# A change to a kernel

A Trainium2 kernel in Tile. Each change is traced through the code before it is run; then its result is given, and at the end why.

## The inputs

From the reference program:

~~~python
D_MODEL = 1024
BATCH = 1
SEQ = 1024
DEPTH = 1
DEC_BATCH = 8
DEC_SEQ = 4
PAST_LEN = 2048
PAGE_SIZE = 128
N_HEADS = 8
N_KV_HEADS = 2
HEAD_DIM = 64
GQA_GROUP = N_HEADS // N_KV_HEADS
ATTN_WIDTH = N_HEADS * HEAD_DIM
KV_WIDTH = N_KV_HEADS * HEAD_DIM
WINDOW = 128
CHUNK = 128
N_GATE_GROUPS = 4
GMLP_WIDTH = D_MODEL - ATTN_WIDTH
GROUP_CH = GMLP_WIDTH // N_GATE_GROUPS
PROJ_WIDTH = ATTN_WIDTH + 2 * KV_WIDTH + 2 * GMLP_WIDTH
D_FF = 2816
RMS_EPS = 1e-6
FFN_RESIDUAL = 0.5
kernel_name = "hymba_gmlp_swa_sink_macaron_step"
_first_inputs = setup_inputs
_narrow_inputs = setup_inputs
~~~

The reference program's inputs, by name, type and shape:

~~~text
x_prompt: float32 [1, 1024, 1024]
x_sample: float32 [8, 4, 1024]
cache_k: float32 [1, 8, 128, 2, 64]
cache_v: float32 [1, 8, 128, 2, 64]
ffn1_norm: float32 [1, 1024]
ffn1_w_gate: float32 [1, 1024, 2816]
ffn1_w_up: float32 [1, 1024, 2816]
ffn1_w_down: float32 [1, 2816, 1024]
mix_norm: float32 [1, 1024]
w_in: float32 [1, 1024, 1792]
attn_sinks: float32 [1, 8]
gmlp_v_norm: float32 [1, 4, 128]
gmlp_w_spatial: float32 [1, 4, 128, 128]
gmlp_b_spatial: float32 [1, 4, 128]
attn_out_norm: float32 [1, 512]
gmlp_out_norm: float32 [1, 512]
w_out: float32 [1, 1024, 1024]
ffn2_norm: float32 [1, 1024]
ffn2_w_gate: float32 [1, 1024, 2816]
ffn2_w_up: float32 [1, 1024, 2816]
ffn2_w_down: float32 [1, 2816, 1024]
final_norm: float32 [1024]
~~~

## The kernel

This version passes the check below. Parts that the changes do not touch are left out, as marked.

~~~python
from collections import deque
from contextlib import ExitStack
import numpy as np
import concourse.bass as bass
import concourse.tile as tile
from concourse import bacc, mybir
from concourse.bass_utils import run_bass_kernel_spmd
from concourse.masks import make_identity
F32 = mybir.dt.float32
F32R = mybir.dt.float32r
BF16 = mybir.dt.bfloat16
I32 = mybir.dt.int32
AF = mybir.ActivationFunctionType
ALU = mybir.AluOpType
AX = mybir.AxisListType
PSUM = bass.MemoryType.PSUM
D = 1024
NF = 22
NP = 11
NT = 1056
H = 528
PC = 264
T = [H, H]
T0 = [0, H]
HPIECES = [[(h, 0, PC), (h, PC, PC)] for h in range(2)]
DOUBLES = [list(range(p, min(p + 2, NP))) for p in range(0, NP, 2)]
NEG = 1.0e30
RATE = [0.5, 0.67, 0.7, 0.5]
ON_POOL = {0: (), 1: (), 2: (1, 4, 6)}
STEPS = [(1, 5, 0, 2), (1, 0, 1, 1), (1, 1, 1, 1)]
LAT = {"rstd": 9.0, "gate": 14.7, "qk": 12.5, "pt": 5.0, "gelu": 7.2, "squares": 7.6, "sample": 12, "burst": 6.5, "keys": 9.6, "norm": 6.5, "factors": 10}
GELU_A = 0.044715 ** 0.5
GELU_C = 0.7978845608028654
def build(nc, tc, ctx, A):
    dbl = ctx.enter_context(tc.tile_pool(name="dbl", bufs=30))
    gp = ctx.enter_context(tc.tile_pool(name="g", bufs=4))
    wp = ctx.enter_context(tc.tile_pool(name="w", bufs=8))
    cp = ctx.enter_context(tc.tile_pool(name="c", bufs=1))
    tp = ctx.enter_context(tc.tile_pool(name="tmp", bufs=9))
    sp = ctx.enter_context(tc.tile_pool(name="small", bufs=4))
    dram = ctx.enter_context(tc.tile_pool(name="dram", bufs=1, space=bass.MemoryType.DRAM))
    psum = ctx.enter_context(ExitStack())
    def psum_pool(banks):
        nonlocal ps
        psum.close()
        ps = psum.enter_context(tc.tile_pool(name=f"ps{banks}", bufs=8 // banks, space=PSUM, reuse_waits="tile"))
    ps = None
    psum_pool(1)
    V, S, G, PE = nc.vector, nc.scalar, nc.gpsimd, nc.tensor
    load = nc.sync.dma_start
    def dtile(nm, shape=(128, 2, H), dt=F32):
        return dbl.tile(list(shape), dt, tag="d", name=nm)
    def gtile(nm, shape=(128, 2, H)):
        return gp.tile(list(shape), F32, tag="g", name=nm)
    def tmp(nm, dt=F32):
        return tp.tile([128, H], dt, tag="tmp", name=nm)
    def pst(nm):
        return ps.tile([128, 512], F32, tag="ps", name=nm)
    def pst2(nm):
        t = ps.tile([128, 2, 512], F32, tag="ps", name=nm)
        return t[:, :, :PC]
    def halves(x):
        return x.rearrange("p (j n) -> p j n", j=2)
    def small(nm, n=4, p=128):
        return sp.tile([p, n], F32, tag=f"s_{nm}", name=nm, bufs=1 if nm[0] == "s" else 2 if nm[0] == "g" else 3)
    class Quad:
        def __init__(self, nm, n, dt=F32, t=None):
            self.t = t or [dtile(f"{nm}{i}", dt=dt) for i in range(n // 2)]
        def __call__(self, k, o, n):
            return self.t[k // 2][:, k % 2, o:o + n]
    ones = cp.tile([128, 128], F32, name="ones")
    V.memset(ones, 1.0)
    ident = cp.tile([128, 128], F32, name="ident")
    make_identity(nc, ident[:])
    gains = cp.tile([128, 44], F32, name="gains")
    rst = cp.tile([128, NT], F32, name="rst")
    def raw_load(src, n=1024):
        raw = wp.tile([128, 1024], F32, tag="raw", name="raw", bufs=6)
        load(raw[:, :n], src)
        return raw
    def wtile(nm, shape=(128, 2, 512)):
        return wp.tile(list(shape), F32R, tag="w", name=nm)
    def wload(src, lo_on=None):
        raw = raw_load(src)
        hi, lo = wtile("whi", (128, 1024)), wtile("wlo", (128, 1024))
        S.copy(hi, raw)
        (lo_on or V).tensor_sub(lo, raw, hi.bitcast(F32))
        return hi, lo
    def wsplit(src):
        w = wtile("wb")
        S.copy(w[:, 0], src)
        V.tensor_sub(w[:, 1], src, w[:, 0].bitcast(F32))
        return w
    def mm3(p, n, w, xh, xl, ks, o, wcol=lambda k: k * 128):
        last = 3 * len(ks) - 1
        for i, k in enumerate(ks):
            for j, (a, b) in enumerate(((0, xh), (0, xl), (1, xh))):
                c = wcol(k)
                PE.matmul(p[:, :n], lhsT=w[a][:, c:c + 128], rhs=b(k, o, n), start=(3 * i + j == 0), stop=(3 * i + j == last))
    def tiny_rsqrt(a, n):
        b, c = small("gr", 5)[:, :n], small("gt", 5)[:, :n]
        V.tensor_scalar(c.bitcast(I32), a.bitcast(I32), 1, None, op0=ALU.arith_shift_right)
# ... lines 103 to 109 left out
        V.scalar_tensor_tensor(a, c, 5.0, b, op0=ALU.add, op1=ALU.mult)
    def busy(n):
        pw = pst("warm")
        for _ in range(n):
            PE.matmul(pw[:, :128], lhsT=ones, rhs=ones, start=True, stop=True)
    def rstd(acc, o, n, mul, eps, put, last=None):
        full, rest = n // 128, n % 128
        nj = full + (rest > 0)
        p = pst("pn")
        terms = [acc] if last is None else [acc, last]
        for t, a in enumerate(terms):
            for j in range(nj):
                m = min(128, n - j * 128)
                PE.matmul(p[:m, j:j + 1], lhsT=a[:, o + j * 128:o + j * 128 + m], rhs=ones[:, 0:1], start=(t == 0 and (j == 0 or last is None)),
                          stop=(t == len(terms) - 1), skip_group_check=last is not None)
            if last is not None:
                busy(7 if t else 4)
        v = small("gv", 5)
        if rest:
            V.memset(v, 1.0)
            V.tensor_scalar(v[:rest, full:nj], p[:rest, full:nj], mul, eps, op0=ALU.mult, op1=ALU.add)
        V.tensor_scalar(v[:, :full], p[:, :full], mul, eps, op0=ALU.mult, op1=ALU.add)
        tiny_rsqrt(v[:, :nj], nj)
        yield 0.3, LAT["rstd"]
        p = pst("pr")
        for j in range(nj):
            m = min(128, n - j * 128)
            if j == 4:
                put(p, o)
                p = pst("pr2")
            PE.matmul(p[:, j % 4 * 128:j % 4 * 128 + m], lhsT=v[:m, j:j + 1].to_broadcast([m, 128]), rhs=ident[:m, :m], start=True, stop=True)
        put(p[:, :n] if nj <= 4 else p[:, :rest], o if nj <= 4 else o + 512)
        yield 1.0, 1
    def squares(acc, x, o, n, first, add=None, on=None):
        s = acc[:, o:o + n] if first else tmp("sq")[:, :n]
        if on is None:
            S.activation(s, x, AF.Square)
        else:
            on.tensor_mul(s, x, x)
        if not first:
            (add or G).tensor_add(acc[:, o:o + n], acc[:, o:o + n], s)
    class Prep:
        def __init__(self, X, g0, plan):
            self.X, self.g0, self.plan = X, g0, plan
            self.hi, self.lo, self.acc = [None] * 2, [None] * 2, [None] * 2
            self.units, self.wait, self.gen, self.known = [0, 0], [[], []], [None] * 2, [False] * 2
        def split(self, h, k):
            n = T[h]
            if self.hi[h] is None:
                self.hi[h] = Quad(f"xh{h}", 8, F32R)
                self.lo[h] = Quad(f"xl{h}", 8, F32R)
            x, hi = self.X[h](k, 0, n), self.hi[h](k, 0, n)
            g = gains[:, self.g0 + k:self.g0 + k + 1]
            i = S.activation(hi, x, AF.Copy, scale=g)
            V.scalar_tensor_tensor(self.lo[h](k, 0, n), x, g, hi.bitcast(F32), op0=ALU.mult, op1=ALU.subtract)
            return i
        def square(self, h, k, add=None, on=None):
            first = self.acc[h] is None
            if first:
                self.acc[h] = tmp("acc")
            squares(self.acc[h], self.X[h](k, 0, T[h]), 0, T[h], first, add, on)
        def chunk(self, h, k):
            self.split(h, k)
            self.square(h, k)
        def evac(self, h, fn):
            self.units[h] += 1
            self.wait[h].append(fn)
            for hh in self.plan.get(sum(self.units), ()):
                self.step(hh)
            for hh in range(2):
                if self.known[hh]:
                    for f in self.wait[hh]:
                        f()
                    self.wait[hh] = []
        def step(self, h):
            if self.gen[h] is None:
                self.gen[h] = self.factors(h)
            next(self.gen[h])
        def factors(self, h):
            def put(p, o):
                t = T0[h] + o
                S.copy(rst[:, t:t + p.shape[-1]], p)
            g = rstd(self.acc[h], 0, T[h], 1.0 / D, 1e-6, put)
            yield next(g)
            y = next(g)
            self.known[h] = True
            yield y
    def rs(h, o, n):
        return rst[:, T0[h] + o:T0[h] + o + n]
    class Blocks:
        def __init__(self, src, parts=None):
            self.w, self.src, self.s = {}, src, None
            if parts is None:
                self.r1, self.r2 = raw_load(src[:, :1024]), raw_load(src[:, 1024:])
            else:
                self.r1, self.r2 = (wp.tile([128, 1024], F32, tag="raw", name="raw", bufs=6) for _ in range(2))
                self.load(*parts)
        def load(self, *parts):
            for q in parts:
                load((self.r1, self.r2)[q // 2][:, q % 2 * 512:q % 2 * 512 + 512], self.src[:, q * 512:(q + 1) * 512])
        def plain(self, *which):
            for k in which:
                self.w[k] = wsplit(self.blocks()[k])
            return self.w
        def sums(self):
            b = self.blocks()
            for dst, x in (("22", "21"), ("21", "11"), ("11", "22"), ("12", "11")):
                V.tensor_add(b[dst], b[dst], b[x])
            return {"s1": b["22"], "s3": b["21"], "s2": b["11"], "s4": b["12"]}
        def __getitem__(self, nm):
            if nm not in self.w:
                if nm[0] == "s" and self.s is None:
                    self.s = self.sums()
                self.w[nm] = wsplit(self.s[nm] if nm[0] == "s" else self.blocks()[{"a": "11"}.get(nm, nm)])
            return self.w[nm]
        def blocks(self):
            return {"22": self.r1[:, :512], "11": self.r1[:, 512:], "21": self.r2[:, :512], "12": self.r2[:, 512:]}
    def operands(X, g0):
        b = {(i, j): [X[j].t[2 * i + kk] for kk in range(2)] for i in range(2) for j in range(2)}
        out = {}
        def norm(i, j):
            for kk in range(2):
                for c in range(2):
                    x, k = b[i, j][kk][:, c], 4 * i + 2 * kk + c
                    V.scalar_tensor_tensor(x, x, gains[:, g0 + k:g0 + k + 1], rs(j, 0, H), op0=ALU.mult, op1=ALU.mult)
        def split(nm, src):
            out[nm] = []
            for kk in range(2):
                hi, lo = dtile("th", dt=F32R), dtile("tl", dt=F32R)
                S.copy(hi, src[kk])
                V.tensor_sub(lo, src[kk], hi.bitcast(F32))
                out[nm].append((hi, lo))
        def each(f):
            for kk in range(2):
                f(kk)
        b11, b12, b21, b22 = b[0, 0], b[0, 1], b[1, 0], b[1, 1]
        def build(nm):
            if nm == "a":
                norm(0, 0)
            elif nm == "s1":
                norm(0, 1)
                each(lambda kk: V.tensor_sub(b11[kk], b11[kk], b12[kk]))
            elif nm == "s2":
                norm(1, 1)
                each(lambda kk: V.scalar_tensor_tensor(b11[kk], b11[kk], -1.0, b22[kk], op0=ALU.mult, op1=ALU.subtract))
            elif nm == "s3":
                each(lambda kk: V.tensor_sub(b12[kk], b22[kk], b12[kk]))
            elif nm == "12":
                norm(1, 0)
            elif nm == "22":
                each(lambda kk: V.scalar_tensor_tensor(b21[kk], b11[kk], -1.0, b21[kk], op0=ALU.mult, op1=ALU.subtract))
            split(nm, {"a": b11, "s1": b11, "s2": b11, "s3": b12, "s4": b22, "12": b21, "22": b21}[nm])
        return out, build
    ORDER = ["a", "s2", "s3", "s1", "s4", "22", "12"]
    SUMS = [3, 4, 6, 7, 8, 10, 12, 14, 15, 16, 18]
    PLAIN = {"22": 0, "a": 512, "12": 1536}
    def ffn(X, P, wgu, wd, residual, first, done, tail):
        ht = {nm: dram.tile([128, NP, H], F32, name=f"ht_{nm}") for nm in ORDER}
        ws = {nm: dram.tile([128, NP, 512], F32, name=f"ws_{nm}") for nm in ("s1", "s2", "s3", "s4")}
        def put_away(p, ga, gb):
            b11, b12, b21, b22 = ga[:, 1], ga[:, 0], gb[:, 1], gb[:, 0]
            m1, m2, t4 = tmp("m1"), tmp("m2"), tmp("t4")
            V.tensor_sub(m1, b11, b12)
            V.tensor_add(m2, b22, m1)
            V.tensor_sub(t4, m2, b21)
            V.tensor_sub(b12, b22, b12)
            for nm, x in (("a", b11), ("s4", b22), ("12", b21), ("s1", m1), ("s2", m2), ("22", t4), ("s3", b12)):
                load(ht[nm][:, p, :], x)
        plan = deque((nm, q) for nm in ORDER for q in DOUBLES)
        loaded, have = deque(), deque()
        rest = deque((h, i) for j in (0, 2) for h in (1, 0) for i in (j, j + 1))
        def fetch(n):
            for nm, q in [plan.popleft() for _ in range(min(n, len(plan)))]:
                n, p0 = len(q), q[0]
                raw, t = wp.tile([128, 1024], F32, tag="raw", name="raw", bufs=6), dtile("ht")
                src = ws[nm][:, p0:p0 + n, :] if nm in ws else wd[p0:p0 + n, :, PLAIN[nm]:PLAIN[nm] + 512].rearrange("p k n -> k p n")
                tc.keep_in_program_order(load(t[:, :n], ht[nm][:, p0:p0 + n, :]))
                tc.keep_in_program_order(load(raw[:, :n * 512].rearrange("p (a n) -> p a n", a=n), src))
                loaded.append((n, raw, t))
        def split(n):
            for n, raw, t in [loaded.popleft() for _ in range(min(n, len(loaded)))]:
                th, tl = dtile("hh", dt=F32R), dtile("hl", dt=F32R)
                if tail and not plan and len(loaded) < 2:
                    wh, wl = (gp.tile([128, 1024], F32R, tag="g", name=x) for x in ("whg", "wlg"))
                else:
                    wh, wl = wtile("whi", (128, 1024)), wtile("wlo", (128, 1024))
                S.copy(wh[:, :n * 512], raw[:, :n * 512])
                V.tensor_sub(wl[:, :n * 512], raw[:, :n * 512], wh[:, :n * 512].bitcast(F32))
                S.copy(th[:, :n], t[:, :n])
                V.tensor_sub(tl[:, :n], t[:, :n], th[:, :n].bitcast(F32))
                have.append([((wh, th, i), (wh, tl, i), (wl, th, i)) for i in range(n)])
        def reload():
            if rest:
                h, i = rest.popleft()
                if type(X[h]) is Quad:
                    X[h] = [None] * 4
                X[h][i] = dtile(f"x{h}{i}")
                tc.keep_in_program_order(load(X[h][i], residual(i, h)))
        def sum_down(p):
            for nm, x in Blocks(wd[p]).sums().items():
                load(ws[nm][:, p, :], x)
        ga, gb = gtile("ga"), gtile("gb")
        raws = [dtile(f"raw_up{i}") for i in range(2)]
        def products(stage, w, h):
            tiles = [(row, j, pst("pg")) for row in range(2) for j in range(2)]
            for k in range(8):
                for half in P.plan.get((stage, k), ()):
                    P.step(half)
                for row, j, p in tiles:
                    wk, c = w[f"{row + 1}{k // 4 + 1}"], k % 4 * 128
                    for i, (a, b) in enumerate(((0, P.hi), (0, P.lo), (1, P.hi))):
                        PE.matmul(p[:, :PC], lhsT=wk[:, a, c:c + 128], rhs=b[h](k, j * PC, PC), start=(k == 0 and i == 0), stop=(k == 7 and i == 2))
            for row, j, p in tiles:
                S.copy(((ga, gb) if stage % 2 == 0 else raws)[row][:, h, j * PC:(j + 1) * PC], p[:, :PC])
        for h in range(2):
            for i in range(2):
                products(2 * h + i, first[i], h)
        psum_pool(2)
        def finish_pair0():
            r = rst.rearrange("p (h n) -> p h n", h=2)
            for g, u in zip((ga, gb), raws):
                V.tensor_mul(g, g, r)
                S.activation(g, g, AF.Silu)
                V.tensor_mul(g, g, r)
                V.tensor_mul(g, g, u)
            return ga, gb
        B, build = operands(X, P.g0)
        units = [(p, m) for p in range(1, NP) for m in range(2)]
        W, st = {}, {}
        def prepare(n):
            if n < len(units):
                W[n] = Blocks(wgu[units[n]])
                for nm in ("a", "12", "22", "s2", "s1", "s3", "s4"):
                    W[n][nm]
        def mm(ps_, n, nm, start):
            w, b = W[n][nm], B[nm]
            for j in range(2):
                for kk in range(4):
                    for i, (a, c) in enumerate(((0, 0), (0, 1), (1, 0))):
                        PE.matmul(ps_[:, j], lhsT=w[:, a, kk * 128:(kk + 1) * 128], rhs=b[kk // 2][c][:, kk % 2, j * PC:(j + 1) * PC],
                                  start=(start and kk == 0 and i == 0), stop=(kk == 3 and i == 2), skip_group_check=True)
        def keep(nm, p):
            t = tmp(nm)
            S.copy(halves(t), p)
            return t
        def begin(n):
            if n < len(units):
                st[n] = pst2("pa")
                mm(st[n], n, "a", True)
        G_ = {1: (gtile("ga"), gtile("gb"))}
        def first_two():
            ga, gb = G_[1]
            for n in range(2):
                W[n] = Blocks(wgu[units[n]])
            a, c, b, t = [None] * 2, [None] * 2, [None] * 2, {}
            def both(nm, ps_, start):
                build(nm)
                for n in range(2):
                    if start:
                        ps_[n] = pst2("pa")
                    mm(ps_[n], n, nm, start)
            def save(nm, dst):
                S.copy(halves(dst), a[0])
                t[nm] = keep(nm, a[1])
            def result(ps_, dst, nm, neg=False):
                V.tensor_add(halves(dst), ps_[0], halves(dst))
                S.activation(dst, dst, AF.Silu, scale=-1.0 if neg else 1.0)
                x = tmp("x")
                V.tensor_add(halves(x), ps_[1], halves(t[nm]))
                if neg:
                    V.scalar_tensor_tensor(dst, x, -1.0, dst, op0=ALU.mult, op1=ALU.mult)
                else:
                    V.tensor_mul(dst, x, dst)
            both("a", a, True)
            save("s", ga[:, 0])
            both("12", b, True)
            result(b, ga[:, 0], "s")
            build("s1")
            for n in range(2):
                W[n]["22"]
            both("s2", a, False)
            save("u", ga[:, 1])
            for n in range(2):
                c[n] = pst2("pc")
                mm(c[n], n, "s1", True)
            both("s3", a, False)
            save("v", gb[:, 1])
            result(c, gb[:, 1], "v", True)
            both("s4", c, False)
            result(c, ga[:, 1], "u")
            pair0 = finish_pair0()
            prepare(2)
            build("22")
            begin(2)
            for n in range(2):
                mm(a[n], n, "22", False)
            S.activation(halves(gb[:, 0]), a[0], AF.Silu, scale=-1.0)
            V.scalar_tensor_tensor(halves(gb[:, 0]), a[1], -1.0, halves(gb[:, 0]), op0=ALU.mult, op1=ALU.mult)
            put_away(0, *pair0)
            put_away(1, *G_.pop(1))
        first_two()
        for n, (p, m) in list(enumerate(units))[2:]:
            a = st.pop(n)
            if m == 0:
                G_[p] = gtile("ga"), gtile("gb")
            ga, gb = G_[p]
            def read(nm, dst):
                if m:
                    return keep(nm, a)
                S.copy(halves(dst), a)
                return dst
            def out(dst, c, t, neg):
                if m == 0:
                    V.tensor_add(halves(dst), c, halves(t))
                    return
                x = tmp("x")
                V.tensor_add(halves(x), c, halves(t))
                if neg:
                    V.scalar_tensor_tensor(dst, x, -1.0, dst, op0=ALU.mult, op1=ALU.mult)
                else:
                    V.tensor_mul(dst, x, dst)
            s = read("s", ga[:, 0])
            b = pst2("pb")
            mm(b, n, "12", True)
            out(ga[:, 0], b, s, False)
            mm(a, n, "s2", False)
            u = read("u", ga[:, 1])
            c = pst2("pc")
            mm(c, n, "s1", True)
            mm(a, n, "s3", False)
            v = read("v", gb[:, 1])
            prepare(n + 1)
            if n == len(units) - 1:
                fetch(2)
            if n in SUMS:
                sum_down(SUMS.index(n))
            out(gb[:, 1], c, v, True)
            begin(n + 1)
            if n == len(units) - 1:
                split(2)
            mm(a, n, "22", False)
            if m == 0:
                S.activation(halves(gb[:, 0]), a, AF.Silu, scale=-1.0)
                S.activation(gb[:, 1], gb[:, 1], AF.Silu, scale=-1.0)
            else:
                V.scalar_tensor_tensor(halves(gb[:, 0]), a, -1.0, halves(gb[:, 0]), op0=ALU.mult, op1=ALU.mult)
            mm(c, n, "s4", False)
            out(ga[:, 1], c, u, False)
            if m == 0:
                S.activation(ga, ga, AF.Silu)
            else:
                if n == len(units) - 1:
                    fetch(2)
                    reload()
                    reload()
                put_away(p, *G_.pop(p))
            W.pop(n)
        U = [gtile(f"u{i}") for i in range(2)]
        def evacuate(nm, d, p, j0, nj):
            def x(row, h):
                c = 4 * row + d
                return (X[h].t if type(X[h]) is Quad else X[h])[c // 2][:, c % 2, j0 * PC:(j0 + nj) * PC].rearrange("p (j n) -> p j n", j=nj)
            def add(row, col, src, by):
                moved[0] = V.scalar_tensor_tensor(x(row, 2 - col), src, by, x(row, 2 - col), op0=ALU.mult, op1=ALU.add)
                if (nm, row, col) in (("s1", 1, 2), ("s4", 0, 2), ("22", 1, 1), ("12", 0, 1)):
                    done(2 - col, j0, nj, 4 * row + d)
            p = p[:, :nj]
            u = halves(U[d // 2][:, d % 2])
            if nm == "a":
                S.copy(u, p)
                add(0, 1, p, 0.5)
            elif nm == "s2":
                V.tensor_sub(u, u, p)
                add(0, 2, u, 0.5)
            elif nm == "s3":
                V.tensor_add(u, u, p)
                add(1, 1, u, -0.5)
                add(1, 2, u, -0.5)
            elif nm == "s1":
                add(1, 2, p, -0.5)
                add(0, 2, p, 0.5)
            else:
                add(*{"s4": (0, 2, p, 0.5), "22": (1, 1, p, -0.5), "12": (0, 1, p, 0.5)}[nm])
        moved = [None]
        for nm in ORDER:
# ... lines 495 to 498 left out
            for bi, size in enumerate(sizes):
# ... lines 500 to 507 left out
                if bi == 0:
                    ps_ = [None] * 4
                end = bi == len(sizes) - 1
                if late and end:
                    tail()
                for j0, nj in ((0, 1), (1, 1)) if late and end else ((0, 2),):
                    for d in range(4):
                        if ps_[d] is None:
                            ps_[d] = pst2("pd")
                        for j in range(j0, j0 + nj):
                            for oi, o in enumerate(ops):
                                for i, (w, t, k) in enumerate(o):
                                    PE.matmul(ps_[d][:, j], lhsT=w[:, k * 512 + d * 128:k * 512 + (d + 1) * 128], rhs=t[:, k, j * PC:(j + 1) * PC],
                                              start=(bi == 0 and oi == 0 and i == 0), stop=(end and oi == len(ops) - 1 and i == 2))
                        if end:
                            evacuate(nm, d, ps_[d][:, j0:j0 + nj], j0, nj)
    def plain_weights(wgu):
        return [Blocks(wgu[0, i]).plain("11", "21", "12", "22") for i in range(2)]
    def pair(x, i, t, n):
        return x[2 * i:2 * i + 2, :, t:t + n].rearrange("k p n -> p k n")
    X = [Quad(f"x{h}", 8) for h in range(2)]
    P1 = Prep(X, 0, {(1, 3): [0], (2, 2): [1], (2, 3): [0], (2, 7): [1]})
    def load_x(h, *ks):
        for k in ks:
            load(X[h](k, 0, H), A["x"][k, :, T0[h]:T0[h] + H])
    load(gains, A["gains"])
    load_x(0, 0)
    gb_ = Blocks(A["f1_gu"][0, 0], (1, 2))
    busy(12)
    P1.split(0, 0)
    load_x(0, 1, 2, 3)
    gb_.load(0, 3)
    gb_.plain("11", "21")
    for k in range(1, 4):
        P1.split(0, k)
    load_x(0, 4, 5, 6, 7)
    first = [gb_.plain("12", "22")]
# ... lines 545 to 569 left out
    class Interleave:
        def __init__(self):
            self.pending, self.active, self.now, self.credit, self.width = deque(), [], 0.0, 0.0, 2
        def later(self, gen, wait=None):
            if wait is not None:
                self.active.append((self.now + wait, False, gen))
            else:
                self.pending.append(gen)
        def step(self, must=False):
            started = sum(a[1] for a in self.active)
            if self.pending and started < self.width:
                self.active.append((self.now, True, self.pending.popleft()))
            ready = [a for a in self.active if a[0] <= self.now] or (must and sorted(self.active, key=lambda a: a[0])[:1])
            if not ready:
                return False
            a = ready[0]
            self.active.remove(a)
            got = next(a[2], None)
            if got:
                self.now += got[0]
                self.credit -= got[0]
                self.active.append((self.now + got[1], a[1], a[2]))
            return True
        def __call__(self, cost, rate):
            self.now += cost
            self.credit = min(self.credit + rate * cost, LAT["burst"])
            while self.credit > 0 and self.step():
                pass
        def until(self, done):
            while not done() and (self.pending or self.active):
                self.step(must=True)
    I = Interleave()
    finished, have_v = {}, set()
    def count(h, which, of):
        finished[h, which] = finished.get((h, which), 0) + 1
        if finished[h, which] == of:
            finished[h, which] = True
            I.later(norm_out(h, which), wait=LAT["norm"])
    QT, UT, GNS = [None] * 2, [None] * 2, [None] * 2
    def gelu2(y, p, r, n):
        s = tmp("gs")
        V.tensor_mul(y, p, r)
        S.activation(s[:, :n], y, AF.Square, scale=GELU_A)
        V.scalar_tensor_tensor(s[:, :n], s[:, :n], 1.0, y, op0=ALU.add, op1=ALU.mult)
        S.activation(s[:, :n], s[:, :n], AF.Tanh, scale=GELU_C)
        V.scalar_tensor_tensor(y, s[:, :n], 1.0, y, op0=ALU.add, op1=ALU.mult)
    def proj(P, h, kind, i, w, rate):
# ... lines 617 to 638 left out
        if kind == "k":
            I.later(new_keys(h), wait=LAT["keys"])
        if kind == "v":
            I.later(values(h, y), wait=LAT["keys"])
        if kind == "g":
            I.later(spatial(h, i, y), wait=LAT["gelu"])
    def new_keys(h):
        p = pst("pt")
# ... lines 647 to 655 left out
    def token_major(y):
        p, p2 = pst("pt"), pst("pt2")
        for j in range(4):
            PE.transpose(p[:, j * 128:(j + 1) * 128], y[:, j * 128:(j + 1) * 128], ident)
        PE.transpose(p2[:16, :128], y[:, 512:528], ident)
        return p, p2
    def values(h, y):
        p, p2 = token_major(y)
        S.copy(VT[:, 4 * h:4 * h + 4, :], p.rearrange("p (j c) -> p j c", j=4))
        S.copy(VS[:, h, :], p2[:16, :128])
        if h == 1:
            load(A["pv"], VT[:, 7, :])
        load(A["svn"][16 * h:16 * h + 16], VS[:, h, :])
        have_v.add(h)
        yield 0.5, 0
# ... lines 671 to 685 left out
        for i, (src, j, m, dst) in enumerate(rows):
# ... lines 687 to 707 left out
    def attention(b):
# ... lines 709 to 713 left out
        Pt = [wp.tile([128, 4, 256], F32, tag="raw", name="P", bufs=6) for c in range(2)]
        mx, nm, sm = small("mx", 8), small("nm", 8), small("den", 8)
# ... lines 716 to 741 left out
        PT = [gtile("PT", (128, 2, 512)) for c in range(2)]
# ... lines 743 to 757 left out
    def sample_attention(h):
# ... lines 759 to 777 left out
        V.tensor_reduce(mc, Sx, axis=AX.X, op=ALU.max)
        V.tensor_scalar(mc, mc, sinks_s, -1.0, op0=ALU.max, op1=ALU.mult)
        S.activation(Sx, Sx, AF.Exp, bias=mc, accum_out=sm)
        S.activation(es, mc, AF.Exp, bias=sinks_s)
        V.tensor_add(es, es, sm)
        V.reciprocal(es, es)
        V.tensor_scalar_mul(Sx, Sx, es)
        cv = tmp("cv")[:, :512].rearrange("p (b k) -> p b k", b=4)
        load(cv, A["cvK"][:, 4 * h:4 * h + 4, :])
        yield 1.5, LAT["sample"]
        p1 = pst("sp1")
        PE.transpose(p1[:, :128], Sx[:, :128], ident)
        PE.transpose(p1[:16, 128:256], Sx[:, 128:144], ident)
        t1 = tmp("spt")
        S.copy(t1[:, :128], p1[:, :128])
        S.copy(t1[:16, 128:256], p1[:16, 128:256])
        yield 0.2, 3
        po = pst("spo")
        PE.matmul(po[:, :128], lhsT=VS[:, h, :], rhs=t1[:16, 128:256], start=True, stop=False)
        for b in range(4):
            c = slice(b * 32, (b + 1) * 32)
            PE.matmul(po[:, c], lhsT=cv[:, b, :], rhs=t1[:, c], start=False, stop=(b == 3))
        pv = po[:, :128].rearrange("p (b c g t) -> p c g b t", b=4, c=2, g=4)
        for c in range(2):
# ... lines 802 to 804 left out
        count(h, 0, 5)
        yield 0.8, 2
    OH, OL, factors = [None] * 2, [None] * 2, {}
    def raw_out(h, which):
        return (QT[h], 16) if which == 0 else (UT[h], 20)
    def norm_out(h, which):
        src, _ = raw_out(h, which)
        n = T[h]
        acc, r = tmp("oacc"), tmp("orst")
        for k in range(4):
            squares(acc, src(k, 0, n), 0, n, k == 0, V)
        yield 0.0, LAT["squares"]
        yield from rstd(acc, 0, n, 1.0 / 512, 1e-6, lambda p, o: S.copy(r[:, o:o + p.shape[-1]], p))
        factors[h, which] = r
    def split_out(h, which):
        I.until(lambda: (h, which) in factors)
        src, g0 = raw_out(h, which)
        n, r = T[h], factors[h, which]
        if OH[h] is None:
            OH[h], OL[h] = [None] * 4, [None] * 4
        for k in range(4):
            c = 4 * which + k
            if c % 2 == 0:
                OH[h][c // 2], OL[h][c // 2] = dtile("oh", dt=F32R), dtile("ol", dt=F32R)
            x, hi, lo = src(k, 0, n), OH[h][c // 2][:, c % 2], OL[h][c // 2][:, c % 2]
            V.scalar_tensor_tensor(x, x, gains[:, g0 + k:g0 + k + 1], r, op0=ALU.mult, op1=ALU.mult)
            S.copy(hi, x)
            V.tensor_sub(lo, x, hi.bitcast(F32))
    def out_proj(h, ds, ws, rate):
        hi, lo = Quad("oh", 8, t=OH[h]), Quad("ol", 8, t=OL[h])
        banks = {}
        for which in (1, 0):
            for d, w in zip(ds, ws):
                for hh, o, n in HPIECES[h]:
                    if which:
                        banks[d, o] = pst("pw")
                    p = banks[d, o]
                    for i, k in enumerate(range(4 * which, 4 * which + 4)):
                        for j, (a, b) in enumerate(((0, hi), (0, lo), (1, hi))):
                            PE.matmul(p[:, :n], lhsT=w[a][:, k * 128:(k + 1) * 128], rhs=b(k, o, n), start=(which == 1 and i == j == 0), stop=(which == 0 and i == 3 and j == 2))
                    if not which:
                        x = X[h](d, o, n)
                        V.tensor_add(x, x, p[:, :n])
                    I(n * 12 / 2400, rate)
                if not which:
                    final(h, d)
    Pm, P2 = Prep(X, 8, {2: [0], 4: [0], 8: [1], 12: [1]}), Prep(X, 24, {(1, 7): [1], (2, 3): [1]})
    def to_mixer(h, j0, nj, d):
        if h == 0:
            Pm.chunk(h, d)
        else:
            Pm.split(h, d)
    ffn(X, P1, A["f1_gu"], A["f1_d"], lambda i, h: pair(A["x"], i, T0[h], H), first, to_mixer, None)
    alibi = wp.tile([128, 8, 256], BF16, tag="w", name="alibi")
    psum_pool(1)
    sinks = cp.tile([128, 8], F32, name="sinks")
    gate_c = wp.tile([128, 2, 4, 128], F32, tag="w", name="gate_c")
    bsp, wt = gate_c[:, 0], gate_c[:, 1]
    bss = cp.tile([128, 4, 16], F32, name="bss")
    wts = cp.tile([16, 4, 16], F32, name="wts")
    sinks_s = cp.tile([128, 1], F32, name="sinks_s")
    KT = dtile("KT", (128, NT))
    VT = dtile("VT", (128, 8, 128))
    VS = cp.tile([16, 2, 128], F32, name="VS")
    kinds = [("k", 0), ("v", 0)] + [(t, i) for t in "qug" for i in range(4)]
    jobs = [("p", h, kind, i) for h in range(2) for kind, i in kinds] + [("o", h, None, ds) for h in range(2) for ds in ((0, 1), (2,), (3,), (4,), (5,), (6,), (7,))]
    spill = dram.tile([8, 128, NT], F32, name="spill")
    def final(h, d):
        P2.square(h, d, V)
        load(spill[d, :, T0[h]:T0[h] + H], X[h](d, 0, H))
        if h:
            P2.split(1, d)
    def weights(t, h, kind, i):
        if t == "p":
            return [wload(A["w_in"][{"k": 0, "v": 1, "q": 2, "u": 6, "g": 10}[kind] + i], lo_on=G if i else None)]
        return [wload(A["w_out"][d]) for d in i]
    todo, have = deque(jobs), deque()
    def ahead(n):
        while todo and sum(len(x) for x in have) < n:
            have.append(weights(*todo.popleft()))
    ahead(2)
    for k in range(8):
        Pm.square(1, k)
    for job in jobs:
        ahead(3)
        w = have.popleft()
        t, h, kind, i = job
        if job == jobs[2]:
            mixer_consts()
        if t == "p":
            proj(Pm, h, kind, i, w[0], RATE[h])
            if (kind, i) == ("q", 3):
                I.later(sample_attention(h))
                for b in range(4 * h, 4 * h + 4):
                    I.later(attention(b))
            if (h, kind, i) == (1, "g", 2):
                split_out(0, 1)
        else:
            if i == (0, 1):
                split_out(h, 0)
                if h:
                    I.later(P2.factors(0), wait=LAT["factors"])
            out_proj(h, i, w, RATE[2 + h])
            if h == 0 and i == (5,):
                split_out(1, 1)
            if h:
                for d in i:
                    P2.split(0, d)
    I.until(lambda: P2.known[0])
    first = plain_weights(A["f2_gu"])
    load(A["skc"], A["ck"][:, 4:128, :])
    load(A["svc"], A["cv"][:, 4:128, :])
    fin, ends, pieces = {}, [], [(0, 0, 2), (1, 0, 1), (1, 1, 1)]
    def last(h, j0, nj, d):
        if (h, d, j0, nj) in STEPS:
            next(ends[0])
        for piece, (hh, j, m) in enumerate(pieces):
            if hh == h and j0 <= j < j0 + nj:
                one(piece, h, j * PC, m * PC, d)
    def tail():
        next(ends[0])
        ends.pop()
    def one(piece, h, o, n, d):
        first = piece not in fin
        if first:
            fin[piece] = tmp("facc")
# ... lines 931 to 938 left out
        def put(p, o2):
            m = p.shape[-1]
            r = tmp("fr")
            S.copy(r[:, :m], p)
            for k in range(8):
                x, g = X[h](k, o + o2, m), gains[:, 32 + k:33 + k]
                if k in ON_POOL[piece]:
                    S.activation(x, x, AF.Copy, scale=g)
                    G.tensor_mul(x, x, r[:, :m])
                else:
                    V.scalar_tensor_tensor(x, x, g, p if piece == 2 else r[:, :m], op0=ALU.mult, op1=ALU.mult)
                if k % 2:
                    load(pair(A["y"], k // 2, T0[h] + o + o2, m), X[h].t[k // 2][:, :, o + o2:o + o2 + m])
        if piece == 2:
            ends.pop()
        ends.append(rstd(fin[piece], 0, n, 1.0 / D, 1e-6, put, end))
    ffn(X, P2, A["f2_gu"], A["f2_d"], lambda i, h: pair(spill, i, T0[h], H), first, last, tail)
    for _ in ends[0]:
        pass
def _heads():
    return np.concatenate([np.arange(64) + 64 * (4 * c + g) for g in range(4) for c in range(2)])
def _ktile(w):
    n = w.shape[1] // 128
    return w.reshape(8, 128, n, 128).transpose(2, 1, 0, 3).reshape(n, 128, 1024)
def _blocks(w):
    b = w.reshape(2, 4, 128, 2, NP, 128).transpose(4, 3, 0, 2, 1, 5).reshape(NP, 2, 2, 128, 512)
    return np.concatenate([b[:, 1, 1], b[:, 0, 0], b[:, 1, 0], b[:, 0, 1]], axis=2)
def _down(w):
    b = w.reshape(2, NP, 128, 2, 512).transpose(1, 3, 0, 2, 4)
    return np.concatenate([b[:, 1, 1], b[:, 0, 0], b[:, 1, 0], b[:, 0, 1]], axis=2)
def _tokens():
    return np.concatenate([np.arange(512), 1024 + np.arange(16), 512 + np.arange(512), 1040 + np.arange(16)])
def _cols(*vs):
    return np.concatenate([v.reshape(-1, 128).T for v in vs], axis=1)
def layout(i):
# ... lines 974 to 987 left out
    a["sinks"] = np.tile(i["attn_sinks"][0][None], (128, 1))
    a["sinks_s"] = np.tile(np.repeat(i["attn_sinks"][0], 4), 4)[:, None]
    a["vn"] = np.tile(i["gmlp_v_norm"][0][None], (16, 1, 1))
    a["bsp"] = np.tile(i["gmlp_b_spatial"][0][None], (128, 1, 1))
    a["bss"] = np.tile(i["gmlp_b_spatial"][0][None, :, :4], (128, 1, 4))
    wt = i["gmlp_w_spatial"][0].transpose(2, 0, 1)
    a["wt"] = wt
    a["wts"] = np.tile(wt[:4, :, :4], (4, 1, 4))
# ... lines 996 to 1002 left out
    row = np.arange(128)
# ... lines 1004 to 1010 left out
OUTS = {"y": (8, 128, NT), "pk": (128, 128), "pv": (128, 128), "skc": (8, 124, 128), "svc": (8, 124, 128),
        "skn": (32, 128), "svn": (32, 128), "scv": (32, 4, 128)}
def program(shapes):
    nc = bacc.Bacc("TRN2", target_bir_lowering=False, num_devices=1, dynamic_dma_scratch_size=1024)
    aps = {k: nc.dram_tensor(k, s, F32, kind="ExternalInput").ap() for k, s in shapes.items()}
    aps.update({k: nc.dram_tensor(k, s, F32, kind="ExternalOutput").ap() for k, s in OUTS.items()})
    with tile.TileContext(nc) as tc, ExitStack() as ctx:
        build(nc, tc, ctx, aps)
    return nc
def kernel(**inputs):
    arrays = layout(inputs)
    nc = program({k: v.shape for k, v in arrays.items()})
    r = run_bass_kernel_spmd(nc, [arrays], core_ids=[0]).results[0]
    y = np.empty((NT, D), np.float32)
    y[_tokens()] = r["y"].reshape(D, NT).T
    kv = [np.concatenate([r[f"s{c}c"], r[f"s{c}n"].reshape(8, 4, 128)], axis=1).reshape(1, 8, 128, 2, 64) for c in "kv"]
    return (y[:1024].reshape(1, 1024, D), y[1024:].reshape(8, 4, D),
            r["pk"].reshape(1, 1, 128, 2, 64), r["pv"].reshape(1, 1, 128, 2, 64),
            kv[0], kv[1], r["scv"].reshape(1, 8, 4, 512))
~~~

## The check

Each version is built for the chip and then run in the instruction-level simulator with its race detector on. The run must end, and the outputs must be finite and agree with the reference within bounds. A version can fail by a data race, a semaphore race, a deadlock, NaN or inf, wrong values, a read of memory that it has not written, or a refusal by the build. The simulator fills memory that was never written with NaN and refuses most reads of bytes that still belong to an earlier tile. Tile gives a tile its slot at its first write; tiles of one tag take their slots in the order in which the code first writes them, while other ready work may be reordered; a deadlock over slots is found when the kernel is built.

## Change 1, to the kernel above

~~~diff
--- before.py
+++ after.py
@@ -28,7 +28,7 @@
 RATE = [0.5, 0.67, 0.7, 0.5]
 ON_POOL = {0: (), 1: (), 2: (1, 4, 6)}
 STEPS = [(1, 5, 0, 2), (1, 0, 1, 1), (1, 1, 1, 1)]
-LAT = {"rstd": 9.0, "gate": 14.7, "qk": 12.5, "pt": 5.0, "gelu": 7.2, "squares": 7.6, "sample": 12, "burst": 6.5, "keys": 9.6, "norm": 6.5, "factors": 10}
+LAT = {"rstd": 9.0, "gate": 14.7, "qk": 12.5, "pt": 5.0, "gelu": 9.0, "squares": 7.6, "sample": 12, "burst": 6.5, "keys": 9.6, "norm": 6.5, "factors": 10}
 GELU_A = 0.044715 ** 0.5
 GELU_C = 0.7978845608028654
 def build(nc, tc, ctx, A):
@@ -261,9 +261,14 @@
             split(nm, {"a": b11, "s1": b11, "s2": b11, "s3": b12, "s4": b22, "12": b21, "22": b21}[nm])
         return out, build
     ORDER = ["a", "s2", "s3", "s1", "s4", "22", "12"]
-    SUMS = [3, 4, 6, 7, 8, 10, 12, 14, 15, 16, 18]
+    SUMS = ([3, 4, 6, 7, 8, 10, 12, 14, 15, 16, 18], [7, 8, 9, 10, 11, 12, 14, 15, 16, 18, 20])
+    EARLY = [2, 3, 4, 5]
     PLAIN = {"22": 0, "a": 512, "12": 1536}
-    def ffn(X, P, wgu, wd, residual, first, done, tail):
+    def early_weights(wgu, n):
+        raw = wp.tile([128, 1024], F32, tag="raw", name="raw", bufs=6)
+        load(raw.rearrange("p (a n) -> p a n", a=2), wgu[n // 2, n % 2].rearrange("k (a b n) -> k a b n", a=2, b=2)[:, :, 1, :])
+        return {"a": wsplit(raw[:, :512]), "12": wsplit(raw[:, 512:])}
+    def ffn(X, P, wgu, wd, residual, first, done, tail, ops=None):
         ht = {nm: dram.tile([128, NP, H], F32, name=f"ht_{nm}") for nm in ORDER}
         ws = {nm: dram.tile([128, NP, 512], F32, name=f"ws_{nm}") for nm in ("s1", "s2", "s3", "s4")}
         def put_away(p, ga, gb):
@@ -308,9 +313,7 @@
         def sum_down(p):
             for nm, x in Blocks(wd[p]).sums().items():
                 load(ws[nm][:, p, :], x)
-        ga, gb = gtile("ga"), gtile("gb")
-        raws = [dtile(f"raw_up{i}") for i in range(2)]
-        def products(stage, w, h):
+        def products(stage, w, h, dst):
             tiles = [(row, j, pst("pg")) for row in range(2) for j in range(2)]
             for k in range(8):
                 for half in P.plan.get((stage, k), ()):
@@ -320,12 +323,15 @@
                     for i, (a, b) in enumerate(((0, P.hi), (0, P.lo), (1, P.hi))):
                         PE.matmul(p[:, :PC], lhsT=wk[:, a, c:c + 128], rhs=b[h](k, j * PC, PC), start=(k == 0 and i == 0), stop=(k == 7 and i == 2))
             for row, j, p in tiles:
-                S.copy(((ga, gb) if stage % 2 == 0 else raws)[row][:, h, j * PC:(j + 1) * PC], p[:, :PC])
-        for h in range(2):
-            for i in range(2):
-                products(2 * h + i, first[i], h)
+                S.copy(dst[row][:, h, j * PC:(j + 1) * PC], p[:, :PC])
+        if ops is None:
+            plain = (gtile("ga"), gtile("gb")), [dtile(f"raw_up{i}") for i in range(2)]
+            for h in range(2):
+                for i in range(2):
+                    products(2 * h + i, first[i], h, plain[i])
         psum_pool(2)
         def finish_pair0():
+            (ga, gb), raws = plain
             r = rst.rearrange("p (h n) -> p h n", h=2)
             for g, u in zip((ga, gb), raws):
                 V.tensor_mul(g, g, r)
@@ -333,13 +339,14 @@
                 V.tensor_mul(g, g, r)
                 V.tensor_mul(g, g, u)
             return ga, gb
-        B, build = operands(X, P.g0)
-        units = [(p, m) for p in range(1, NP) for m in range(2)]
-        W, st = {}, {}
+        B, build = ops or operands(X, P.g0)
+        units = [(p, m) for p in range(0 if ops else 1, NP) for m in range(2)]
+        sums = SUMS[1 if ops else 0]
+        W, st, A11 = {}, {}, {}
         def prepare(n):
             if n < len(units):
                 W[n] = Blocks(wgu[units[n]])
-                for nm in ("a", "12", "22", "s2", "s1", "s3", "s4"):
+                for nm in ("22", "s2", "s1", "s3", "s4") if n in A11 else ("a", "12", "22", "s2", "s1", "s3", "s4"):
                     W[n][nm]
         def mm(ps_, n, nm, start):
             w, b = W[n][nm], B[nm]
@@ -355,15 +362,45 @@
         def begin(n):
             if n < len(units):
                 st[n] = pst2("pa")
-                mm(st[n], n, "a", True)
-        G_ = {1: (gtile("ga"), gtile("gb"))}
+                mm(st[n], n, "s2" if n in A11 else "a", True)
+        G_ = {}
+        def early():
+            slots = [dtile(f"a11{i}")[:, j] for i in range(len(EARLY) // 2) for j in range(2)]
+            for i, n in enumerate(EARLY):
+                p, m = units[n]
+                W[n] = first[i] if i < len(first) else early_weights(wgu, n)
+                if m == 0:
+                    G_[p] = (gtile("ga"), None)
+                dst = G_[p][0][:, 0]
+                a = pst2("pa")
+                mm(a, n, "a", True)
+                A11[n] = slots[i]
+                S.copy(halves(A11[n]), a)
+                if i < 2:
+                    P.step(1)
+                b = pst2("pb")
+                mm(b, n, "12", True)
+                if m == 0:
+                    V.tensor_add(halves(dst), b, halves(A11[n]))
+                    S.activation(dst, dst, AF.Silu)
+                else:
+                    x = tmp("x")
+                    V.tensor_add(halves(x), b, halves(A11[n]))
+                    V.tensor_mul(dst, x, dst)
+                W.pop(n)
+                if i in (1, 2):
+                    build("s1" if i == 1 else "s2")
+        if ops:
+            early()
+        G_[units[0][0]] = gtile("ga"), gtile("gb")
         def first_two():
-            ga, gb = G_[1]
+            ga, gb = G_[units[0][0]]
             for n in range(2):
                 W[n] = Blocks(wgu[units[n]])
             a, c, b, t = [None] * 2, [None] * 2, [None] * 2, {}
             def both(nm, ps_, start):
-                build(nm)
+                if nm not in B:
+                    build(nm)
                 for n in range(2):
                     if start:
                         ps_[n] = pst2("pa")
@@ -384,7 +421,8 @@
             save("s", ga[:, 0])
             both("12", b, True)
             result(b, ga[:, 0], "s")
-            build("s1")
+            if "s1" not in B:
+                build("s1")
             for n in range(2):
                 W[n]["22"]
             both("s2", a, False)
@@ -397,7 +435,7 @@
             result(c, gb[:, 1], "v", True)
             both("s4", c, False)
             result(c, ga[:, 1], "u")
-            pair0 = finish_pair0()
+            pair0 = None if ops else finish_pair0()
             prepare(2)
             build("22")
             begin(2)
@@ -405,15 +443,20 @@
                 mm(a[n], n, "22", False)
             S.activation(halves(gb[:, 0]), a[0], AF.Silu, scale=-1.0)
             V.scalar_tensor_tensor(halves(gb[:, 0]), a[1], -1.0, halves(gb[:, 0]), op0=ALU.mult, op1=ALU.mult)
-            put_away(0, *pair0)
-            put_away(1, *G_.pop(1))
+            if pair0:
+                put_away(0, *pair0)
+            put_away(units[0][0], *G_.pop(units[0][0]))
         first_two()
         for n, (p, m) in list(enumerate(units))[2:]:
             a = st.pop(n)
             if m == 0:
-                G_[p] = gtile("ga"), gtile("gb")
+                G_[p] = G_[p][0] if n in A11 else gtile("ga"), gtile("gb")
             ga, gb = G_[p]
             def read(nm, dst):
+                if n in A11:
+                    dst = tmp(nm) if m else dst
+                    V.tensor_add(halves(dst), a, halves(A11[n]))
+                    return dst
                 if m:
                     return keep(nm, a)
                 S.copy(halves(dst), a)
@@ -428,11 +471,12 @@
                     V.scalar_tensor_tensor(dst, x, -1.0, dst, op0=ALU.mult, op1=ALU.mult)
                 else:
                     V.tensor_mul(dst, x, dst)
-            s = read("s", ga[:, 0])
-            b = pst2("pb")
-            mm(b, n, "12", True)
-            out(ga[:, 0], b, s, False)
-            mm(a, n, "s2", False)
+            if n not in A11:
+                s = read("s", ga[:, 0])
+                b = pst2("pb")
+                mm(b, n, "12", True)
+                out(ga[:, 0], b, s, False)
+                mm(a, n, "s2", False)
             u = read("u", ga[:, 1])
             c = pst2("pc")
             mm(c, n, "s1", True)
@@ -441,22 +485,26 @@
             prepare(n + 1)
             if n == len(units) - 1:
                 fetch(2)
-            if n in SUMS:
-                sum_down(SUMS.index(n))
+            if n in sums:
+                sum_down(sums.index(n))
             out(gb[:, 1], c, v, True)
             begin(n + 1)
             if n == len(units) - 1:
                 split(2)
             mm(a, n, "22", False)
+            v = a
+            if n in A11:
+                v = halves(read("v2", gb[:, 0]))
             if m == 0:
-                S.activation(halves(gb[:, 0]), a, AF.Silu, scale=-1.0)
+                S.activation(halves(gb[:, 0]), v, AF.Silu, scale=-1.0)
                 S.activation(gb[:, 1], gb[:, 1], AF.Silu, scale=-1.0)
             else:
-                V.scalar_tensor_tensor(halves(gb[:, 0]), a, -1.0, halves(gb[:, 0]), op0=ALU.mult, op1=ALU.mult)
+                V.scalar_tensor_tensor(halves(gb[:, 0]), v, -1.0, halves(gb[:, 0]), op0=ALU.mult, op1=ALU.mult)
             mm(c, n, "s4", False)
             out(ga[:, 1], c, u, False)
             if m == 0:
-                S.activation(ga, ga, AF.Silu)
+                y = ga[:, 1] if n in A11 else ga
+                S.activation(y, y, AF.Silu)
             else:
                 if n == len(units) - 1:
                     fetch(2)
@@ -521,8 +569,6 @@
                                               start=(bi == 0 and oi == 0 and i == 0), stop=(end and oi == len(ops) - 1 and i == 2))
                         if end:
                             evacuate(nm, d, ps_[d][:, j0:j0 + nj], j0, nj)
-    def plain_weights(wgu):
-        return [Blocks(wgu[0, i]).plain("11", "21", "12", "22") for i in range(2)]
     def pair(x, i, t, n):
         return x[2 * i:2 * i + 2, :, t:t + n].rearrange("k p n -> p k n")
     X = [Quad(f"x{h}", 8) for h in range(2)]
@@ -791,7 +837,7 @@
         t1 = tmp("spt")
         S.copy(t1[:, :128], p1[:, :128])
         S.copy(t1[:16, 128:256], p1[:16, 128:256])
-        yield 0.2, 3
+        yield 0.2, 5
         po = pst("spo")
         PE.matmul(po[:, :128], lhsT=VS[:, h, :], rhs=t1[:16, 128:256], start=True, stop=False)
         for b in range(4):
@@ -830,10 +876,14 @@
             V.scalar_tensor_tensor(x, x, gains[:, g0 + k:g0 + k + 1], r, op0=ALU.mult, op1=ALU.mult)
             S.copy(hi, x)
             V.tensor_sub(lo, x, hi.bitcast(F32))
+    def parts_of(h):
+        return 0 if OH[h] is None else 2 * sum(x is not None for x in OH[h])
     def out_proj(h, ds, ws, rate):
-        hi, lo = Quad("oh", 8, t=OH[h]), Quad("ol", 8, t=OL[h])
+        hi, lo = (Quad("o", 8, t=x[h]) for x in (OH, OL))
         banks = {}
         for which in (1, 0):
+            if not which and parts_of(h) < 8:
+                split_out(h, 0)
             for d, w in zip(ds, ws):
                 for hh, o, n in HPIECES[h]:
                     if which:
@@ -848,7 +898,7 @@
                     I(n * 12 / 2400, rate)
                 if not which:
                     final(h, d)
-    Pm, P2 = Prep(X, 8, {2: [0], 4: [0], 8: [1], 12: [1]}), Prep(X, 24, {(1, 7): [1], (2, 3): [1]})
+    Pm, P2 = Prep(X, 8, {1: [0], 5: [0], 8: [1], 12: [1]}), Prep(X, 24, {})
     def to_mixer(h, j0, nj, d):
         if h == 0:
             Pm.chunk(h, d)
@@ -872,8 +922,6 @@
     def final(h, d):
         P2.square(h, d, V)
         load(spill[d, :, T0[h]:T0[h] + H], X[h](d, 0, H))
-        if h:
-            P2.split(1, d)
     def weights(t, h, kind, i):
         if t == "p":
             return [wload(A["w_in"][{"k": 0, "v": 1, "q": 2, "u": 6, "g": 10}[kind] + i], lo_on=G if i else None)]
@@ -883,6 +931,7 @@
         while todo and sum(len(x) for x in have) < n:
             have.append(weights(*todo.popleft()))
     ahead(2)
+    first, ops = [], operands(X, P2.g0)
     for k in range(8):
         Pm.square(1, k)
     for job in jobs:
@@ -901,17 +950,18 @@
                 split_out(0, 1)
         else:
             if i == (0, 1):
-                split_out(h, 0)
-                if h:
+                if h == 0:
+                    split_out(h, 0)
+                else:
                     I.later(P2.factors(0), wait=LAT["factors"])
             out_proj(h, i, w, RATE[2 + h])
             if h == 0 and i == (5,):
                 split_out(1, 1)
-            if h:
-                for d in i:
-                    P2.split(0, d)
-    I.until(lambda: P2.known[0])
-    first = plain_weights(A["f2_gu"])
+            if h and i in ((3,), (4,)):
+                I.until(lambda: P2.known[0])
+                ops[1]("a" if i == (3,) else "12")
+            if h and i in ((6,), (7,)):
+                first.append(early_weights(A["f2_gu"], EARLY[len(first)]))
     load(A["skc"], A["ck"][:, 4:128, :])
     load(A["svc"], A["cv"][:, 4:128, :])
     fin, ends, pieces = {}, [], [(0, 0, 2), (1, 0, 1), (1, 1, 1)]
@@ -952,7 +1002,7 @@
         if piece == 2:
             ends.pop()
         ends.append(rstd(fin[piece], 0, n, 1.0 / D, 1e-6, put, end))
-    ffn(X, P2, A["f2_gu"], A["f2_d"], lambda i, h: pair(spill, i, T0[h], H), first, last, tail)
+    ffn(X, P2, A["f2_gu"], A["f2_d"], lambda i, h: pair(spill, i, T0[h], H), first, last, tail, ops)
     for _ in ends[0]:
         pass
 def _heads():
~~~

### Trace

1. Hunks in order.
- `LAT["gelu"]` goes from 7.2 to 9.0, which is interleaving time only.
- `SUMS` becomes a pair of lists. `EARLY = [2, 3, 4, 5]` and `early_weights` are new; the latter uses tags "raw" (6) and "w" (8).
- `ffn` gains `ops=None`, `products` takes `dst`, and the plain products run only when `ops is None`.
- `units` starts at p=0 when `ops` is given. `A11` holds early products. `prepare`, `begin` and `read` branch on it.
- `early()` is new. It writes `a11` tiles (tag "d", bufs=30), `ga` tiles (tag "g", 4) and two-bank PSUM tiles, makes two `P.step(1)` calls, and builds "s1" and "s2".
- `first_two` skips operands already built, and pair 0 is conditional.
- The main loop skips "a"/"12" for early units and adds `A11[n]` in reads "u", "v" and "v2".
- `plain_weights` is removed. A sample yield goes from 3 to 5.
- `out_proj` calls `split_out(h, 0)` between its two passes. `P2`'s plan is empty and `P2.split` is gone.
- `operands(X, P2.g0)` is made before the jobs. "a" and "12" are built after jobs (3,) and (4,) of half 1, and early weights are loaded after (6,) and (7,).

2. `early_weights`: `_blocks` concatenates 22, 11, 21, 12, each of 512 columns. The view `k (a b n)` with a=b=2, taken at `[:, :, 1, :]`, picks columns 512:1024 (block 11) and 1536:2048 (block 12). These go to "a" and "12" in that order. For n=2, `wgu[1, 0]` equals `units[2]` with p starting at 0. For n=5 it is `wgu[2, 1]`. The indices agree.

3. Does `out_proj` read an empty entry of `OH`? For h=1, `split_out(1, 1)` ran after job (0, (5,)) and filled entries 2 and 3. Pass which=1 reads k=4..7, so entries 2 and 3. `parts_of(1)` is then 4, below 8, so `split_out(1, 0)` fills entries 0 and 1 of the same list object that the Quad holds. Pass which=0 finds them. For h=0 both are filled beforehand. During that `I.until`, four one-bank tiles are open out of eight. Half 0's `out_proj` also calls `I(...)` with four open. The bodies of the attention generators are left out, so their exact count is not formed here.

4. Are the norm factors ready? Building "a" and "12" reads `rs(0, 0, H)`, and `I.until(lambda: P2.known[0])` stands before them. "s1" and "s2" read `rs(1, ...)`. `P.step(1)` at i=0 performs the sum and rsqrt, and at i=1 it runs `put` and sets `known[1]`. `build("s1")` follows at the end of i=1. `P2.acc[1]` received all eight `final(1, d)` calls. The in-place order a, 12, s1, s2 matches the first FFN's order, so the values hold.

5. Is the algebra of early units kept? In a normal unit, bank a accumulates "a", then "s2", "s3" and "22", with reads s, u, v and the final one. In an early unit it starts at "s2" with `start=True`, and each later read adds `A11[n]`. The "22" result goes through `read("v2", gb[:, 0])`, and its sign handling is unchanged. `ga[:, 0]` is finished in `early()`, so the final Silu covers only `ga[:, 1]`. This is consistent.

6. Tag "g": `early()` opens `ga` for p=1 and p=2, and `first_two` takes two more, making 4 of 4. The first `put_away` frees two, then unit 2 takes one `gb`. Unit 4 takes another. This fits.

7. Tag "d" has `bufs=30`. How many tiles does `slots` make? The line is `[dtile(f"a11{i}")[:, j] for i in range(len(EARLY) // 2) for j in range(2)]`. The element expression, with its `dtile` call, is evaluated for every (i, j): (0,0), (0,1), (1,0), (1,1). That is four separate tiles, each used in one half only, not two tiles shared by two units. `A11[n] = slots[i]` for i=0..3, and `S.copy(halves(A11[n]), a)` writes each, so all four take a slot inside `early()`.

8. How many slots do the operands take? `split` in `operands` makes `hi` and `lo` for kk=0 and 1, so 4 tiles per name. The seven names a, 12, s1, s2, s3, s4, 22 give 28. In the second FFN, units 6 to 21 still multiply by every one of the seven (`mm` with "a", "12", "s2", "s1", "s3", "22", "s4"), so none of the 28 is released while early units run.

9. When is the first `a11` tile released? `A11[2]` has its last read in `read("v2", gb[:, 0])`, which adds bank a after `mm(a, n, "22", False)`. That matmul reads all four tiles of `B["22"]` (kk // 2 is 0 and 1, c is 0 and 1). So all of "22" must be written before any of the four `a11` tiles can go. `A11[3]`, `A11[4]` and `A11[5]` are last read later still.

10. The count at that point is 28 operand tiles + 4 `a11` tiles = 32, against 30 slots, even if every X tile is already dead. By order of first write, "a" and "12" come first, then the `a11` tiles with s1 and s2 among them, then s3, s4 and 22.

11. Could reordering help, as it might for `raws` in the first FFN? There `finish_pair0` needs no operand that is still unbuilt, so it can run ahead and free `raws`. Here the release of `a11` depends on the matmuls of "22", whose tiles lack slots. Running the in-place step of "22" early does free b11, yet X contributes nothing to the 32. Following the slots: after s3, the operands hold 20 and `a11` 4, with b21 and b22 still 4, making 28 once b11 is free. s4 kk=0 takes 2, reaching 30. b22[0] goes, giving 29, and the kk=1 `th` makes 30. Then `tl` needs a slot while b22[1] is still read by the very `tensor_sub` that writes `tl`. The block comes already at s4. No other "d" tile can die, since b21 is needed by "22", whose first writes come after s4's. The cycle is closed.

12. Remaining places. The hidden down-projection lines assign `ops`, now also a parameter name, but the closures that read it have run by then. `early()`'s PSUM tiles are closed by a copy or add before the next is opened, within four two-bank slots. Nothing there is met before the slot cycle.

13. Weighing: data order, factors, block indices and accumulation hold. The one fault found is certain on every schedule: 32 tiles of tag "d" must be live together where 30 slots exist, and the release of any `a11` tile waits on an operand that cannot get its slot. The forecast is a deadlock over slots, found when the kernel is built.

Verdict before the run: it deadlocks (chance of passing: 4 in 100).

### Result

The version deadlocked.

~~~text
DeadlockException: Deadlock detected!
Tile gv_19982 (needed by I-19983, InstMemset from kernel.py::129) is waiting for a slot of tag 's_gv' of pool 'small' (bufs=2); all of that tag's slots are held by gv_19480, gv_19816.
Tile tl_12903 (needed by I-12905, InstTensorTensor from kernel.py::240) is waiting for a slot of tag 'd' of pool 'dbl' (bufs=30); all of that tag's slots are held by a110_12275, a110_12276, a111_12277, a111_12278, th_11986, th_11990, th_12060, th_12064, th_12423, th_12427, th_12499, th_12503, th_12828, th_12832, th_12898, th_12902, tl_11987, tl_11991, tl_12061, tl_12065, tl_12424, tl_12428, tl_12500, tl_12504, tl_12829, tl_12833, tl_12899, x02_5695, x03_5709, x13_5633.
Tile pa_12998 (needed by I-12999, InstMatmult from kernel.py::356) is waiting for a slot of tag 'ps' of pool 'ps2' (bufs=4); all of that tag's slots are held by pa_12579, pa_12607, pc_12770, pc_12798.
Tile wb_12985 (needed by I-12986, InstTensorCopy from kernel.py::91) is waiting for a slot of tag 'w' of pool 'w' (bufs=8); all of that tag's slots are held by wb_12699, wb_12702, wb_12906, wb_12933, wb_12969, wb_12976, wb_12979, wb_12982.
Tile raw_13467 (needed by I-13468, InstDMACopy from kernel.py::79) is waiting for a slot of tag 'raw' (without tag= or offset=, a tile's tag is its name) of pool 'w' (bufs=6); all of that tag's slots are held by raw_12967, raw_13139, raw_13141, raw_13294, raw_13296, raw_13465.
If the tiles on a line above must be live at the same time, raise bufs= for their tag or give some of them another tag.
  line 1072, in kernel: nc = program({k: v.shape for k, v in arrays.items()})
  line 1067, in program: with tile.TileContext(nc) as tc, ExitStack() as ctx:
~~~

## Trying a fix

Steps 7 to 11 found this: `tl_12903` waits for tag 'd' with all 30 slots held by 12 `th`, 11 `tl`, four `a11` tiles and x02, x03, x13. The repair tried here takes the early products off 'd'. Pairing them in two tiles still needs 28 + 2 + b21[1] = 31 while the last `tl` of "22" is written. Tag "tmp" fits the half-size data.

~~~diff
--- before.py
+++ after.py
@@ -366,5 +366,5 @@
         G_ = {}
         def early():
-            slots = [dtile(f"a11{i}")[:, j] for i in range(len(EARLY) // 2) for j in range(2)]
+            slots = [tmp(f"a11{i}") for i in range(len(EARLY))]
             for i, n in enumerate(EARLY):
                 p, m = units[n]
~~~

Without `a11`, tag 'd' peaks at 29: 28 operand tiles and b21[1]. Tag "tmp" has 9 slots and no added space: four early products plus `u`, `v` and `x` in `first_two` make 7, and the three tiles of `put_away` also make 7. Later units release their products as they go. The other waits in the message should follow from the `tl` wait. What remains is a race or a wrong value in the new code that the build failure hid. Chance of passing: 84 in 100.

The patched version passed the check.

The pass confirms that the build gets past the slot wait and that race checks and values hold in the simulator; the patched version was not run on a chip. The 29 is the count while the second FFN's operands are built, not a bound on the tag in other phases: at the last unit, `fetch(2)` asks for two `ht` tiles of the same tag. The patch cures the fault: no early product takes a `d` slot any more, and units 2 to 5 keep their early products. It gives up room in "tmp": up to four of its 9 slots are held, each until its unit's `v2` read, so fewer temporaries can overlap. That the other waits followed from the `tl` wait fits the pass, but was not tested apart.

## Why change 1 failed

The rule comes from the code and the message: a tile keeps its slot until its last use, so that use must not depend on a tile that still has to get a slot of the same tag when no other slot of the tag can come free for it. The seven operands are each read again by the later units, and the last read of an early product follows the matmuls of "22". Before the change no `A11` tile existed, and `raws` in the first FFN are freed by `finish_pair0`, which needs no operand still to be built. The operands then had the tag nearly to themselves.

On a chip. The build stops while the instructions are being ordered, so no program exists and nothing reaches a chip.

The trace in hindsight. Steps 7 to 11 decided it, and they hold. Step 7 counted the comprehension's four tiles, steps 8 to 10 set the demand against the slots, and step 11 named the very instruction that blocks.

Step 12 leans on left-out down-projection lines for where `ops` is assigned, and step 3 leaves the attention tiles uncounted. The build's stop did not settle the data order and algebra of steps 2, 4 and 5. The patched version keeps those lines and passed, which bears them out as far as the check goes.

To carry over. When a change adds tiles to a tag already nearly filled by operands that live through a whole phase, count every `dtile` call a comprehension makes. Then check whether the new tiles' last read waits for an operand whose own tiles still need slots of that tag, and whether enough other slots can come free for them.
